# A change to a kernel

A Trainium2 kernel in Tile. Each change is traced through the code before it is run; then its result is given, and at the end why.

## The inputs

From the reference program:

~~~python
D_MODEL = 1024
BATCH = 1
SEQ = 1024
DEPTH = 1
DEC_BATCH = 1
DEC_SEQ = 32
PAST_LEN = 512
CHUNK = 64
D_MIX = D_MODEL
D_CONV = D_MIX // 2
D_RET = D_MIX - D_CONV
N_RET_HEADS = 4
HEAD_DIM = D_RET // N_RET_HEADS
CONV_WIDTH = 31
D_FF = 2816
ROPE_THETA = 10000.0
EPS = 1e-6
D_IN = 2 * D_CONV + 4 * D_RET
kernel_name = "hybrid_conformer_retention_stream_step"
_first_inputs = setup_inputs
_narrow_inputs = setup_inputs
~~~

The reference program's inputs, by name, type and shape:

~~~text
x_prompt: float32 [1, 1024, 1024]
x_sample: float32 [1, 32, 1024]
state_conv: float32 [1, 1, 30, 512]
state_ret: float32 [1, 1, 4, 128, 128]
ffn1_norm_pre: float32 [1, 1024]
ffn1_w_gate: float32 [1, 1024, 2816]
ffn1_w_up: float32 [1, 1024, 2816]
ffn1_w_down: float32 [1, 2816, 1024]
ffn1_norm_post: float32 [1, 1024]
mix_norm_pre: float32 [1, 1024]
w_in: float32 [1, 1024, 3072]
conv_w: float32 [1, 31, 512]
conv_b: float32 [1, 512]
conv_ln_g: float32 [1, 512]
conv_ln_b: float32 [1, 512]
ret_gn_g: float32 [1, 512]
w_out: float32 [1, 1024, 1024]
mix_norm_post: float32 [1, 1024]
ffn2_norm_pre: float32 [1, 1024]
ffn2_w_gate: float32 [1, 1024, 2816]
ffn2_w_up: float32 [1, 1024, 2816]
ffn2_w_down: float32 [1, 2816, 1024]
ffn2_norm_post: float32 [1, 1024]
~~~

## The kernel

This version passes the check below.

~~~python
import heapq
from contextlib import ExitStack
import numpy as np
import concourse.bass as bass
import concourse.tile as tile
from concourse import mybir
from concourse._compat import with_exitstack
F32 = mybir.dt.float32
F32R = mybir.dt.float32r
AF = mybir.ActivationFunctionType
ALU = mybir.AluOpType
P = 128
D = 1024
KD = D // P
FF = 2816
NF = FF // P
NP = NF // 2
TS = 32
TP = 1024
T = TS + TP
PAST = 512
Q = 264
HT = 2 * Q
GAP = 30
NCV = 4
CW = 31
H = 4
EPS = 1e-6
GAMMA = [1.0 - 2.0 ** (-5 - h) for h in range(H)]
NG, GW = 6, 88
RCH = [[(0, TS), (32, 124), (156, 124), (280, 124), (404, 124)],
       [(0, 106), (106, 106), (212, 106), (318, 105), (423, 105)]]
DBLK = [(0, 1), (1, 2), (3, 2), (5, 2), (7, 4)]
VEC = {}
_o = 0
for _n, _w in (("f1pre", 8), ("f1post", 8), ("mpre", 8), ("mpost", 8), ("f2pre", 8), ("f2post", 8),
               ("cw", NCV * CW), ("cb", NCV), ("lg", NCV), ("lb", NCV), ("gn", H), ("zc", H), ("ex", H)):
    VEC[_n] = _o
    _o += _w
NVEC = _o
WBUFS = 7
FBUFS = 4
TAP_STEP = 1.0
RET_DELAY = (6.0, 11.0, 4.0, 5.0)
SPREAD = 5.0
NORM_DELAY = (2.0, 3.0)
BEGIN_DELAY = 14.0
SPILL_STEP = (1.4, 2.8, 5.6, 9.0)
POST_STEP = 3.0
MAKE_STEP = (4.5, 9.0)
KEEP_DELAY = 5.0
NEXT_DELAY = (16.0, 3.0)
MM_US = 0.124
@with_exitstack
def layer_kernel(ctx: ExitStack, tc: tile.TileContext, a: dict, o: dict):
    nc = tc.nc
    PS = bass.MemoryType.PSUM
    cst = ctx.enter_context(tc.tile_pool(name="cst", bufs=1))
    tp = ctx.enter_context(tc.tile_pool(name="tp", bufs=8))
    wp = ctx.enter_context(tc.tile_pool(name="wp", bufs=WBUFS))
    fp = ctx.enter_context(tc.tile_pool(name="fp", bufs=FBUFS))
    sml = ctx.enter_context(tc.tile_pool(name="sml", bufs=2))
    psm = ctx.enter_context(tc.tile_pool(name="psm", bufs=1, space=PS))
    pss = ctx.enter_context(tc.tile_pool(name="pss", bufs=2, space=PS))
    drm = ctx.enter_context(tc.tile_pool(name="drm", bufs=1, space=bass.MemoryType.DRAM))
    vec = cst.tile([P, NVEC], F32, name="vec")
    idn = cst.tile([P, P], F32, name="idn")
    one = cst.tile([P, P], F32, name="one")
    msk = cst.tile([P, P], F32, name="msk")
    mhalf = cst.tile([P, 8], F32, name="mhalf")
    uid = [0]
    def nm(s):
        uid[0] += 1
        return f"{s}_{uid[0]}"
    now = [0.0]
    pend = []
    def at(t, fn):
        uid[0] += 1
        heapq.heappush(pend, (t, uid[0], fn))
    def later(dt, fn):
        at(now[0] + dt, fn)
    def advance(dt):
        now[0] += dt
        while pend and pend[0][0] <= now[0]:
            heapq.heappop(pend)[2]()
    def held(ins):
        if last_mm:
            tc.add_manual_dep(ins.ins, last_mm[0], mybir.DependencyInfo(
                mybir.DependencyClass.NoSync, mybir.DependencyReason.SCHED_ONLY), reason="load")
    def load(out, in_):
        held(nc.sync.dma_start(out=out, in_=in_))
    last_mm = []
    def step():
        t, _, fn = heapq.heappop(pend)
        now[0] = max(now[0], t)
        fn()
    def flush():
        while pend:
            step()
    def col(name, i):
        return vec[:, VEC[name] + i:VEC[name] + i + 1]
    def ftile(s):
        return fp.tile([P, 8, Q], F32, name=nm(s), tag="f")
    def gtile(s):
        return fp.tile([P, 8, Q], F32, name=nm(s), tag="g", bufs=2)
    def flat(x):
        return x.rearrange("p s c -> p (s c)")
    def stt(n, s, tag="st"):
        return pss.tile([P, 512], F32, name=nm(s), tag=tag)[:, :n]
    def split(x, n, dve):
        hi = wp.tile([P, 4 * P], F32R, name=nm("whi"), tag="wh")[:, :n]
        lo = wp.tile([P, 4 * P], F32R, name=nm("wlo"), tag="wl")[:, :n]
        nc.scalar.activation(hi, x[:, :n], AF.Copy)
        (nc.vector if dve else nc.gpsimd).tensor_tensor(lo, x[:, :n], hi, ALU.subtract)
        return hi, lo
    def raw():
        return wp.tile([P, 4 * P], F32, name=nm("raw"), tag="raw", bufs=5)
    def fetch(t, src, i, nk):
        nc.sync.dma_start(out=t.rearrange("p (k c) -> p k c", k=nk), in_=src[:, i])
    def prep(src, nk, kind, dve_lo, late):
        ws = []
        def seven():
            n = nk * P
            w, keep = src if isinstance(src, tuple) else (src, None)
            a11, a12, a21, a22, s2 = (raw()[:, :n] for _ in range(5))
            for t, i in ((a11, 0), (a21, 1), (a22, 2), (a12, 3)):
                fetch(t, w, i, nk)
            yield
            s1 = wp.tile([P, 4 * P], F32, name=nm("s1"), tag="s1", bufs=1)[:, :n]
            v = nc.vector
            v.tensor_tensor(s1, a21, a22, ALU.add)
            v.tensor_tensor(s2, s1, a11, ALU.subtract)
            v.tensor_tensor(a21, a11, a21, ALU.subtract)
            yield
            for p, x in enumerate((a11, s1, a12, s2, a12, a22, a21)):
                if p == 4:
                    v.tensor_tensor(a12, a12, s2, ALU.subtract)
                if keep and p in (0, 2, 5):
                    pair = []
                    for from_, t in zip(keep, ("wh", "wl")):
                        y = wp.tile([P, 4 * P], F32R, name=nm("w" + t), tag=t)
                        load(y.bitcast(F32), from_[:, (0, None, 1, None, None, 3)[p]])
                        pair.append(y)
                    ws.append(tuple(pair))
                else:
                    ws.append(split(x, n, p in dve_lo))
                yield
        def packed():
            n = nk * P
            per = 4 // nk
            r = [raw() for _ in range((6 + per) // per)]
            a11, s1, a12, s2, s4, a22, s3 = (r[p // per][:, p % per * n:p % per * n + n] for p in range(7))
            for t, i in ((a11, 0), (s3, 1), (a22, 2), (a12, 3)):
                fetch(t, src, i, nk)
            yield
            v = nc.vector
            v.tensor_tensor(s1, s3, a22, ALU.add)
            v.tensor_tensor(s2, s1, a11, ALU.subtract)
            v.tensor_tensor(s4, a12, s2, ALU.subtract)
            v.tensor_tensor(s3, a11, s3, ALU.subtract)
            yield
            for p, x in enumerate(r):
                m = min(per, 7 - p * per) * n
                hi, lo = split(x, m, p in dve_lo)
                ws.extend((hi[:, o:o + n], lo[:, o:o + n]) for o in range(0, m, n))
                yield
        def plain():
            n = nk * P
            w, kept = src if isinstance(src, tuple) else (src, ())
            t = []
            def get():
                t.append(raw()[:, :n])
                fetch(t[-1], w, (0, 3, 1, 2)[len(t) - 1], nk)
            for p in range(3 if late else 4):
                get()
            yield
            yield
            for p in range(4):
                if len(t) == p:
                    get()
                pair = split(t[p], n, p in dve_lo)
                ws.append(pair)
                for to, x in zip(kept, pair):
                    later(KEEP_DELAY, lambda to=to, x=x, p=p: nc.sync.dma_start(out=to[:, p], in_=x.bitcast(F32)))
                yield
        def ready_made():
            for p in range(4):
                tags = ("wh", "wl") if p < 3 else ("raw", "raw")
                pair = []
                for x, t in zip(src, tags):
                    w = wp.tile([P, 4 * P], F32R, name=nm("w" + t), tag=t, **({"bufs": 5} if t == "raw" else {}))
                    load(w.bitcast(F32), x[:, p])
                    pair.append(w)
                ws.append(tuple(pair))
            yield
        return ws, {"seven": seven, "packed": packed, "plain": plain, "made": ready_made}[kind]()
    made_w, to_make = {}, []
    def kept(name):
        made_w[name] = tuple(drm.tile([P, 4, 4 * P], F32, name=nm("wm")) for _ in range(2))
        return made_w[name]
    def make_later(name, src):
        hi, lo = kept(name)
        to_make.extend((src, hi, lo, q) for q in (0, 1))
    def unit_once(name, src, visit):
        if name in made_w:
            unit(made_w[name], 4, [visit], kind="made")
        else:
            unit((src, kept(name)), 4, [visit], kind="plain")
    def make_weights(dt):
        if to_make:
            later(dt, lambda x=to_make.pop(0): make_pair(*x))
    def make_pair(src, hi, lo, q):
        n = 4 * P
        g = flat(fp.tile([P, 8, Q], F32R, name=nm("mk"), tag="g", bufs=2))
        x, h = g[:, 0:2 * n], g[:, 2 * n:4 * n]
        for i, b in enumerate(((0, 3), (1, 2))[q]):
            load(x[:, i * n:(i + 1) * n].bitcast(F32).rearrange("p (k c) -> p k c", k=4), src[:, b])
        def split2():
            nc.scalar.activation(h, x.bitcast(F32), AF.Copy)
            nc.gpsimd.tensor_tensor(x, x.bitcast(F32), h, ALU.subtract)
        def store():
            for to, v in ((hi, h), (lo, x)):
                nc.sync.dma_start(out=to[:, 2 * q:2 * q + 2], in_=v.bitcast(F32).rearrange("p (a c) -> p a c", a=2))
        later(MAKE_STEP[0], split2)
        later(MAKE_STEP[1], store)
    PART = ((0, 0), (1, 0), (0, 1), (1, 1), (0, 2), (1, 3), (1, 2))
    def differences(b, d):
        v = nc.vector
        v.tensor_tensor(d[:, 0], b[:, 3], b[:, 0], ALU.subtract)
        v.tensor_tensor(d[:, 1], b[:, 2], d[:, 0], ALU.subtract)
        v.tensor_tensor(d[:, 2], b[:, 2], b[:, 3], ALU.subtract)
        v.tensor_tensor(d[:, 3], b[:, 1], d[:, 1], ALU.subtract)
    def ttiles():
        return [tp.tile([P, n, Q], F32R, name=nm(t), tag=t) for t, n in (("tah", 3), ("tal", 3), ("tbh", 4), ("tbl", 4))]
    def seven(t):
        return [(t[2 * a][:, i], t[2 * a + 1][:, i]) for a, i in PART]
    def tbuild(b, d, dst, j, kp):
        t = ttiles()
        nc.scalar.activation(t[0], b[:, 0:3], AF.Copy)
        nc.vector.tensor_tensor(t[1], b[:, 0:3], t[0], ALU.subtract)
        def rest():
            differences(b, d)
            nc.scalar.activation(t[2], d, AF.Copy)
            nc.vector.tensor_tensor(t[3], d, t[2], ALU.subtract)
            dst[j][kp] = seven(t)
        return t, rest
    def tplain(b, dst, j, kp):
        hi = tp.tile([P, 4, Q], F32R, name=nm("tbh"), tag="tbh")
        lo = tp.tile([P, 4, Q], F32R, name=nm("tbl"), tag="tbl")
        nc.scalar.activation(hi, b, AF.Copy)
        nc.vector.tensor_tensor(lo, b, hi, ALU.subtract)
        dst[j][kp] = four(hi, lo)
    def four(hi, lo):
        return [(hi[:, i], lo[:, i]) for i in (0, 3, 1, 2)]
    def pieces(f):
        return f[:, 0:4:3], f[:, 1:3]
    def bank(s, bufs):
        return psm.tile([P, 512], F32, name=nm(s), tag=s, bufs=bufs)[:, :Q]
    def ready(tj, nk):
        while len(tj) < nk or None in [tj.get(k) for k in range(nk)]:
            step()
    def visit_plain(ws, tj, nk, evict, after, between, early=False):
        blocks = [(m, s) for m in (0, 1) for s in (0, 1)]
        def part(m, s, k, ps):
            w = slice(k * P, (k + 1) * P)
            for i in (0, 1):
                (wh, wl), (xh, xl) = ws[2 * m + i], tj[k][2 * i + s]
                for n, (l, r) in enumerate(((wh, xh), (wh, xl), (wl, xh))):
                    mm = nc.tensor.matmul(ps, l[:, w], r, start=k == 0 and i == 0 and n == 0,
                                          stop=k == nk - 1 and i == 1 and n == 2)
            last_mm[:] = [mm.ins.name]
            advance(6 * MM_US)
        def out(m, s):
            return bank(*(("px", 2) if s == 0 else ("py", 1) if m else ("pz", 1)))
        if early:
            ps = {}
            for k in range(nk):
                while k not in tj:
                    step()
                for b in blocks:
                    if k == 0:
                        ps[b] = out(*b)
                    part(*b, k, ps[b])
                between()
            for b in blocks:
                evict(*b, ps[b])
        else:
            ready(tj, nk)
            for b in blocks:
                ps = out(*b)
                for k in range(nk):
                    part(*b, k, ps)
                between()
                evict(*b, ps)
        after()
    def visit(ws, tj, nk, dst, acc, after, between):
        ready(tj, nk)
        def first(to, ps):
            if acc:
                nc.vector.tensor_tensor(to, to, ps, ALU.add)
            else:
                nc.scalar.activation(to, ps, AF.Copy)
        def add(to, ps):
            nc.vector.tensor_tensor(to, to, ps, ALU.add)
        def product(p, ps, start):
            for k in range(nk):
                w = slice(k * P, (k + 1) * P)
                (wh, wl), (xh, xl) = ws[p], tj[k][p]
                for i, (l, r) in enumerate(((wh, xh), (wh, xl), (wl, xh))):
                    mm = nc.tensor.matmul(ps, l[:, w], r, start=start and k == 0 and i == 0,
                                          stop=k == nk - 1 and i == 2, skip_group_check=True)
                last_mm[:] = [mm.ins.name]
                advance(3 * MM_US)
            between()
        x = bank("px", 2)
        product(0, x, True)
        first(dst[0], x)
        z = bank("pz", 1)
        product(1, z, True)
        first(dst[3], z)
        y = bank("py", 1)
        product(2, y, True)
        add(dst[0], y)
        product(3, x, False)
        first(dst[1], x)
        product(4, z, False)
        add(dst[1], z)
        y = bank("py", 1)
        product(5, y, True)
        first(dst[2], y)
        product(6, x, False)
        add(dst[3], x)
        add(dst[2], x)
        after()
    program = []
    def unit(src, nk, visits, dve_lo=(), kind="seven"):
        program.append((src, nk, visits, dve_lo, kind))
    trickle = []
    def run(opening):
        made = [prep(s, nk, kind, dl, n > 0 and program[n - 1][4] == "made") for n, (s, nk, _, dl, kind) in enumerate(program)]
        made.append(([], iter(())))
        next(made[0][1])
        opening()
        for _ in made[0][1]:
            pass
        next(made[1][1])
        for n, (src, nk, visits, _, kind) in enumerate(program):
            ws = made[n][0]
            nxt = made[n + 1][1]
            each = 4 if kind in ("plain", "made") else 7
            total = each * len(visits)
            if n + 1 < len(program):
                nkind = program[n + 1][4]
                pieces_ = {"seven": 7, "packed": (7 * program[n + 1][1] + 3) // 4, "plain": 4, "made": 1}[nkind]
                if nkind == kind == "seven":
                    plan = [max(0, total - 8 - (total > 7) * 3)] + [total - 7 + i for i in range(7)]
                else:
                    plan = [0] + [total - 1 - (pieces_ - 1 - i) * max(1, min(2, (total - 1) // pieces_)) for i in range(pieces_)]
            else:
                plan = []
            count = [0]
            def between():
                i = count[0]
                count[0] += 1
                for _ in range(plan.count(i)):
                    next(nxt, None)
                while trickle and trickle[0][0] <= now[0]:
                    trickle.pop(0)[1]()
            for before, tj, dst, acc, after in visits:
                if before:
                    before()
                if kind in ("plain", "made"):
                    visit_plain(ws, tj, nk, dst, after, between, acc)
                else:
                    visit(ws, tj, nk, dst(), acc, after, between)
            for _ in nxt:
                pass
            if n + 2 < len(program):
                next(made[n + 2][1])
            made[n] = None
    class Norm:
        def __init__(self, n, hold=False):
            self.n, self.got, self.hold = n, 0, hold
        def add(self, x, dt=0.0, sq=None):
            def first(sq=sq):
                if sq is None:
                    sq = fp.tile([P, 4, Q], F32, name=nm("sq"), tag="sq", bufs=1)
                nc.scalar.activation(sq, x, AF.Square)
                a, b = sq[:, 0:4:2], sq[:, 1:4:2]
                if self.got:
                    nc.vector.tensor_tensor(self.ss, self.ss, a, ALU.add)
                    nc.vector.tensor_tensor(self.ss, self.ss, b, ALU.add)
                else:
                    self.ss = fp.tile([P, 2, Q], F32, name=nm("ss"), tag="ss", bufs=2)
                    nc.vector.tensor_tensor(self.ss, a, b, ALU.add)
                self.got += 1
            if dt:
                later(dt, first)
            else:
                first()
        def finish(self, inv, mul, done, dt=NORM_DELAY):
            def first():
                assert self.got == self.n
                sp = stt(8, "sp")
                for g in range(NG):
                    s, c = divmod(g * GW, Q)
                    mm = nc.tensor.matmul(sp[:GW, g:g + 1], self.ss[:, s, c:c + GW], one[:, 0:1], start=True, stop=True)
                    if self.hold:
                        held(mm)
                v = sml.tile([P, 8], F32, name=nm("v"), tag="v")[:GW, :NG]
                r = sml.tile([P, 8], F32, name=nm("r"), tag="r")
                nc.vector.tensor_scalar(v, sp[:GW, :NG], inv / mul ** 2, EPS / mul ** 2, ALU.mult, ALU.add)
                nc.gpsimd.tensor_tensor(r[:GW, :NG], v, mhalf[:GW, :NG], ALU.pow)
                def second():
                    rb = self.ss
                    for s in range(2):
                        bc = stt(Q, "bc", "op")
                        for c in range(Q // GW):
                            g = s * (Q // GW) + c
                            nc.tensor.matmul(bc[:, c * GW:(c + 1) * GW], r[:GW, g:g + 1].to_broadcast([GW, P]), idn[:GW, :GW],
                                             start=True, stop=True)
                        nc.scalar.activation(rb[:, s], bc, AF.Copy)
                    done(rb)
                later(dt[1], second)
            later(dt[0], first)
    def half(j):
        return slice(j * HT, (j + 1) * HT)
    def two(x):
        return x.rearrange("p (s c) -> p s c", s=2)
    def groups(fs):
        return [f[:, 4 * i:4 * i + 4] for f in fs for i in (0, 1)]
    def pre_norm(j, bs, nrm, g, dst, also=None, plain=False, dt=NORM_DELAY, then=lambda: None, slow=False, keep=None):
        def done(rb):
            if keep is not None:
                keep["rb"] = rb
                later(0.1, lambda: go(rb))
            else:
                go(rb)
        def go(rb):
            if also is not None:
                ex = [tp.tile([P, 4, Q], F32R, name=nm("ex"), tag=t) for t in ("tbh", "tbl")]
            rest = []
            def scaled(kp, b):
                for i, x in enumerate(pieces(b)):
                    nc.vector.scalar_tensor_tensor(x, x, col(g, 2 * kp + i), rb, ALU.mult, ALU.mult)
                if plain:
                    tplain(b, dst, j, kp)
            for kp, b in enumerate(bs):
                if slow:
                    later(SPREAD * kp, lambda kp=kp, b=b: scaled(kp, b))
                    continue
                scaled(kp, b)
                if plain:
                    continue
                if kp % 2 == 0:
                    d = gtile("df")
                t, r = tbuild(b, d[:, 4 * (kp % 2):4 * (kp % 2) + 4], dst, j, kp)
                if also is not None:
                    hi, lo = (x[:, kp] for x in ex)
                    nc.scalar.activation(hi, b[:, 3], AF.Copy)
                    nc.vector.tensor_tensor(lo, b[:, 3], hi, ALU.subtract)
                    r11, r21, r22 = ((t[0][:, i], t[1][:, i]) for i in range(3))
                    also[j][kp] = [r11, (hi, lo), r21, r22]
                    rest.append(r)
                else:
                    r()
            for i, r in enumerate(rest):
                if keep is not None:
                    later(11.0 + 3.0 * i, r)
                else:
                    r()
            then()
        nrm.finish(1.0 / D, 1.0, done, dt)
    def residual(j, res):
        xs = []
        for k in range(KD):
            t = "tah" if k % 2 else "tal"
            xs.append(tp.tile([P, 3, Q], F32, name=nm("xs"), tag=t)[:, 0:2])
            load(flat(xs[k]), res[k, :, half(j)])
        return xs
    def post_norm(j, fs, nrm, xs, g, mul, out, gpre, dst, also=None, plain=False, slow=False):
        def done(rb):
            n2 = Norm(4)
            def pair(kp, b):
                for k, y in zip((2 * kp, 2 * kp + 1), pieces(b)):
                    nc.vector.scalar_tensor_tensor(y, y, col(g, k), rb, ALU.mult, ALU.mult)
                    nc.vector.tensor_tensor(y, y, xs[k], ALU.add)
                    nc.sync.dma_start(out=two(out[k, :, half(j)]), in_=y)
                if gpre is not None:
                    n2.add(b, 1.5 if slow else 2.5)
            for kp, b in enumerate(groups(fs)):
                if slow or gpre is not None:
                    later((SPREAD if slow else 2.5) * kp, lambda kp=kp, b=b: pair(kp, b))
                else:
                    pair(kp, b)
            if gpre is not None:
                pre_norm(j, groups(fs), n2, gpre, dst, also if j == 0 else None, plain,
                         (4 * SPREAD, 4.0) if slow else NEXT_DELAY, slow=slow)
        nrm.finish(1.0 / D, mul, done, (4.0, 4.0) if slow else NORM_DELAY)
    def ffn(xt, wgu, wdn, res, gpost, out, gpre, nxt, lead, first, key):
        hth = drm.tile([NP, 2, P, 7, Q], F32, name=nm("hth"))
        htl = drm.tile([NP, 2, P, 7, Q], F32, name=nm("htl"))
        hb = {}
        def up_unit(fp_, j):
            def gate_dst():
                f = hb[fp_, j] = ftile("h")
                return [f[:, i] for i in (0, 3, 1, 2)]
            def gate_after():
                f = hb[fp_, j]
                nc.scalar.activation(f[:, 0:4], f[:, 0:4], AF.Silu)
            def up_dst():
                f = hb[fp_, j]
                return [f[:, i] for i in (4, 7, 5, 6)]
            def up_after():
                f = hb[fp_, j]
                nc.vector.tensor_tensor(f[:, 0:4], f[:, 0:4], f[:, 4:8], ALU.mult)
                spill()
            def spill():
                f = hb.pop((fp_, j))
                raw4 = fp_ >= DBLK[-1][0]
                hi = fp.tile([P, 8, Q], F32R, name=nm("hh"), tag="g", bufs=2)
                lo = fp.tile([P, 8, Q], F32R, name=nm("hl"), tag="g", bufs=2)
                def part(a, b, o):
                    nc.scalar.activation(hi[:, a:b], f[:, a + o:b + o], AF.Copy)
                    nc.vector.tensor_tensor(lo[:, a:b], f[:, a + o:b + o], hi[:, a:b], ALU.subtract)
                def store():
                    n = 4 if raw4 else 7
                    nc.sync.dma_start(out=hth[fp_, j, :, :n], in_=hi[:, :n].bitcast(F32))
                    nc.sync.dma_start(out=htl[fp_, j, :, :n], in_=lo[:, :n].bitcast(F32))
                if raw4:
                    later(SPILL_STEP[0], lambda: part(0, 4, 0))
                    later(SPILL_STEP[2], store)
                    return
                later(SPILL_STEP[0], lambda: part(0, 3, 0))
                later(SPILL_STEP[1], lambda: differences(f[:, 0:4], f[:, 4:8]))
                later(SPILL_STEP[2], lambda: part(3, 7, 1))
                later(SPILL_STEP[3], store)
            def place(m, s):
                return hb[fp_, j][:, ((0, 3), (1, 2))[m][s]]
            def gate_before():
                hb[fp_, j] = ftile("h")
            raw_x = key == 1 and fp_ == 0
            def gate_evict(m, s, ps):
                if raw_x:
                    while "rb" not in un:
                        step()
                    nc.vector.tensor_tensor(place(m, s), ps, un["rb"][:, s], ALU.mult)
                    ps = place(m, s)
                nc.scalar.activation(place(m, s), ps, AF.Silu)
            def up_evict(m, s, ps):
                if raw_x:
                    nc.vector.tensor_tensor(place(m, s), place(m, s), un["rb"][:, s], ALU.mult)
                nc.vector.tensor_tensor(place(m, s), place(m, s), ps, ALU.mult)
            if j == 0 and fp_ < lead:
                x = un if raw_x else first[j]
                return (gate_before, x, gate_evict, fp_ == 0, lambda: None), (None, x, up_evict, False, spill)
            return (None, xt[j], gate_dst, False, gate_after), (None, xt[j], up_dst, False, up_after)
        for j in (0, 1):
            for f in range(lead):
                for i in (0, 1):
                    if j == 0:
                        unit_once((key, f, i), wgu[f, i], up_unit(f, j)[i])
                    else:
                        unit((wgu[f, i], made_w[key, f, i]), 4, [up_unit(f, j)[i]], (4,))
        for f in range(lead, NP):
            vs = [up_unit(f, j) for j in (0, 1)]
            for i in (0, 1):
                v0, v1 = vs[0][i], vs[1][i]
                if f == NP - 1 and i == 1:
                    v1 = (lambda: build(0, 2, 8.0, 0.0), *v1[1:])
                unit(wgu[f, i], 4, [v0, v1])
        ys = [[], []]
        sums = [None, None]
        xs = [None, None]
        def alloc():
            for j in (0, 1):
                ys[j] += [ftile("ys"), ftile("ys")]
        hts = [[{}, {}] for _ in DBLK]
        def load_t(b, j, k):
            kp = DBLK[b][0] + k
            if b == len(DBLK) - 1:
                t = [tp.tile([P, 4, Q], F32R, name=nm(x), tag=x) for x in ("tbh", "tbl")]
                hts[b][j][k] = four(*t)
                parts = [(t[0], hth, slice(0, 4)), (t[1], htl, slice(0, 4))]
            else:
                t = ttiles()
                hts[b][j][k] = seven(t)
                parts = list(zip(t, (hth, htl, hth, htl), (slice(0, 3), slice(0, 3), slice(3, 7), slice(3, 7))))
            return [lambda x=x, n=n, src=src: load(x.bitcast(F32), src[kp, j, :, n]) for x, src, n in parts]
        def build(b, free, us, wait):
            nk = DBLK[b][1]
            todo = [(j, k) for j in (0, 1) for k in range(nk)]
            n = min(free, len(todo))
            for i, (j, k) in enumerate(todo):
                t = now[0] + (us / n * i if i < n else wait)
                parts = 2 if b == len(DBLK) - 1 else 4
                for q in range(parts):
                    def one(q=q, j=j, k=k):
                        if q == 0:
                            got[b, j, k] = load_t(b, j, k)
                        got[b, j, k][q]()
                    trickle.append((t + (us / n / parts * q if i < n else 0.0), one))
        got = {}
        for b, (k0, nk) in enumerate(DBLK):
            last = b == len(DBLK) - 1
            def dn_visit(m, j, before, b=b, last=last):
                def block(i, s):
                    return ys[j][m // 2][:, 4 * (m % 2) + ((0, 3), (1, 2))[i][s]]
                def dst():
                    return [block(i, s) for i in (0, 1) for s in (0, 1)]
                def evict(i, s, ps):
                    nc.vector.tensor_tensor(block(i, s), block(i, s), ps, ALU.add)
                def after():
                    if last:
                        if m == 0:
                            sums[j] = Norm(4)
                            xs[j] = residual(j, res)
                        sums[j].add(ys[j][m // 2][:, 4 * (m % 2):4 * (m % 2) + 4])
                        if m == 3:
                            post_norm(j, ys[j], sums[j], xs[j], gpost, 0.5, out, gpre, nxt, None, True, j == 1 and gpre is not None)
                return (before, hts[b][j], evict if last else dst, not last and b > 0, after)
            def start(b=b, nk=nk):
                if b == 0:
                    alloc()
                if b + 1 < len(DBLK):
                    us = 21 * nk * MM_US
                    build(b + 1, 8 - 2 * nk, max(5 * us, 16.0), 7 * us)
            def make_first():
                for i in range(len(to_make) if key == 1 else 0):
                    make_weights(1.0 + 7.5 * i)
            src = [wdn[m, :, :, k0:k0 + nk] for m in range(4)]
            if last:
                for j in (0, 1):
                    for m in range(4):
                        unit(src[m], nk, [dn_visit(m, j, make_first if m == j == 0 else None)], (), "plain")
            else:
                for m in range(4):
                    unit(src[m], nk, [dn_visit(m, j, start if m == j == 0 else None) for j in (0, 1)], (), "packed")
    def mixer(xt, wt):
        cd = drm.tile([NCV, P, T], F32, name="cd")
        rd = drm.tile([H, P, T], F32, name="rd")
        sd = drm.tile([H, P, P], F32, name="sd")
        cf = {}
        hf = {}
        U0 = 4 * Q
        S = {}
        turn = {}
        def conv_unit(i, j):
            nu = HT + (CW - 1) * (2 - j)
            def before():
                f = cf[i, j] = ftile("cu")
                u = flat(f)[:, U0:U0 + nu]
                if j == 0:
                    load(u[:, 0:CW - 1], a["sconv"][:, i, :])
                    held(nc.gpsimd.memset(u[:, CW - 1 + TS:2 * (CW - 1) + TS], 0.0))
                else:
                    nc.gpsimd.tensor_copy(u[:, 0:CW - 1], cf[i])
            def evict(m, s, ps):
                f = cf[i, j]
                u = flat(f)[:, U0:U0 + nu]
                if m == 0:
                    nc.scalar.activation(f[:, s], ps, AF.Sigmoid)
                else:
                    o0 = (CW - 1) * (2 - j) + s * Q
                    c0 = TS if j == s == 0 else 0
                    nc.vector.tensor_tensor(u[:, o0 + c0:o0 + Q], f[:, s, c0:], ps[:, c0:], ALU.mult)
                    if c0:
                        nc.vector.tensor_tensor(u[:, CW - 1:CW - 1 + TS], f[:, s, :TS], ps[:, :TS], ALU.mult)
            def after():
                f = cf[i, j]
                x = flat(f)
                u = x[:, U0:U0 + nu]
                if j == 0:
                    nc.sync.dma_start(out=o["convs"][:, i, :], in_=u[:, TS:TS + CW - 1])
                    tl = sml.tile([P, CW - 1], F32, name=nm("tl"), tag=f"tl{i}", bufs=1)
                    nc.gpsimd.tensor_copy(tl, u[:, nu - (CW - 1):])
                    cf[i] = tl
                else:
                    nc.sync.dma_start(out=o["convp"][:, i, :], in_=u[:, nu - (CW - 1):])
                m = nu - (CW - 1)
                cc = x[:, 0:m]
                w = VEC["cw"] + i * CW
                taps.append((i, j, u, cc, m, w, 0))
                if len(taps) == 1:
                    at(now[0], lambda: tap(now[0]))
            return (before, xt[j], evict, False, after)
        taps = []
        def tap(t0):
            i, j, u, cc, m, w, t = taps[0]
            if t == 0:
                nc.vector.tensor_scalar(cc, u[:, 0:m], vec[:, w:w + 1], col("cb", i), ALU.mult, ALU.add)
            else:
                nc.vector.scalar_tensor_tensor(cc, u[:, t:t + m], vec[:, w + t:w + t + 1], cc, ALU.mult, ALU.add)
            if t + 1 < CW:
                taps[0] = (i, j, u, cc, m, w, t + 1)
            else:
                taps.pop(0)
                cf.pop((i, j))
                if j == 0:
                    nc.sync.dma_start(out=cd[i, :, 0:TS], in_=cc[:, 0:TS])
                    nc.sync.dma_start(out=cd[i, :, TS:HT], in_=cc[:, TS + GAP:])
                else:
                    nc.sync.dma_start(out=cd[i, :, half(1)], in_=cc)
                done.add(("c", i, j))
                go_on(j)
            if taps:
                at(t0 + TAP_STEP, lambda: tap(t0 + TAP_STEP))
        done = set()
        def go_on(j):
            if ("x", j) not in done:
                return
            if all(("c", i, j) in done for i in range(NCV)) and ("cn", j) not in done:
                done.add(("cn", j))
                jobs.append(lambda: conv_norm(j))
            if all(("r", h, j) in done for h in range(H)) and ("rb", j) not in done:
                done.add(("rb", j))
                jobs.append(lambda: ret_build(j))
            next_job()
        jobs, busy = [], []
        def next_job():
            if jobs and not busy:
                busy.append(1)
                later(0.5, jobs.pop(0))
        def job_done():
            busy.clear()
            next_job()
        def conv_norm(j):
            f = gtile("cn")
            bs = groups([f])
            cs = [x for b in bs for x in pieces(b)]
            for i in range(NCV):
                load(cs[i], two(cd[i, :, half(j)]))
            s = fp.tile([P, 2, Q], F32, name=nm("cs"), tag="ss", bufs=2)
            for i in range(1, NCV):
                nc.vector.tensor_tensor(s, s if i > 1 else cs[0], cs[i], ALU.add)
            def mean():
                for b in range(2):
                    mb = stt(Q, "mb", "op")
                    nc.tensor.matmul(mb, one, s[:, b], start=True, stop=True)
                    for i in range(NCV):
                        nc.vector.scalar_tensor_tensor(cs[i][:, b], mb, -1.0 / (NCV * P), cs[i][:, b], ALU.mult, ALU.add)
                n2 = Norm(2)
                n2.add(bs[0], 3.0)
                n2.add(bs[1], 4.5)
                n2.finish(1.0 / (NCV * P), 1.0, scale, (7.0, 3.0))
            def scale(rb):
                for i in range(NCV):
                    nc.vector.tensor_tensor(cs[i], cs[i], rb, ALU.mult)
                    nc.scalar.activation(cs[i], cs[i], AF.Silu, scale=col("lg", i), bias=col("lb", i))
                    if i % 2:
                        tplain(bs[i // 2], wt, j, i // 2)
                job_done()
            later(5.0, mean)
        def ret_build(j):
            f = gtile("rf")
            for h in range(H):
                load(pieces(f[:, 4 * (h // 2):4 * (h // 2) + 4])[h % 2], two(rd[h, :, half(j)]))
            for i in (0, 1):
                tplain(f[:, 4 * i:4 * i + 4], wt, j, 2 + i)
            job_done()
        def head_unit(h, j):
            def qk_before():
                hf[h, j] = ftile("hd")
                if h == 0:
                    for x, t in (("cos", "tah"), ("sin", "tal")):
                        hf[x] = tp.tile([P, 3, Q], F32, name=nm(x), tag=t)[:, 0:2]
                        load(hf[x], two(a[x][:, half(j)]))
                hf["sw"] = [tp.tile([P, 3, Q], F32, name=nm("sw"), tag=t)[:, 0:2] for t in ("tah", "tal")]
            def qk_evict(m, s, ps):
                sw = hf["sw"][m][:, s]
                nc.scalar.activation(sw[0:64], ps[64:128], AF.Copy)
                nc.scalar.activation(sw[64:128], ps[0:64], AF.Copy)
                nc.vector.tensor_tensor(hf[h, j][:, 2 * m + s], ps, hf["cos"][:, s], ALU.mult)
            def qk_after():
                f = hf[h, j]
                for m, sw in enumerate(hf["sw"]):
                    t = f[:, 2 * m:2 * m + 2]
                    nc.vector.tensor_tensor(sw, sw, hf["sin"], ALU.mult)
                    nc.vector.tensor_tensor(t, t, sw, ALU.add)
            def vg_evict(m, s, ps):
                nc.scalar.activation(hf[h, j][:, 4 + 2 * m + s], ps, AF.Silu if m else AF.Copy)
            def vg_after():
                f = hf[h, j]
                t = {x: flat(f[:, 2 * i:2 * i + 2]) for i, x in enumerate("qkvg")}
                for c, (r0, L) in enumerate(RCH[j]):
                    retain(h, j, c, r0, L, t)
            return (qk_before, xt[j], qk_evict, False, qk_after), (None, xt[j], vg_evict, False, vg_after)
        def retain(h, j, c, r0, L, t):
            smp = j == 0 and c == 0
            rt = RET_DELAY
            q, k, v = (t[x][:, r0:r0 + L] for x in "qkv")
            def first():
                kvs = stt(3 * P, "kvs")
                kp, vp, sp = kvs[:, 0:P], kvs[:, P:2 * P], kvs[:, 2 * P:2 * P + L]
                nc.tensor.transpose(kp[:L], k, idn)
                nc.tensor.transpose(vp[:L], v, idn)
                nc.tensor.matmul(sp[:L], k, q, start=True, stop=True)
                kt = sml.tile([P, P], F32, name=nm("kt"), tag="kt")
                nc.scalar.activation(kt[:L], kp[:L], AF.Copy, scale=float(GAMMA[h] ** L))
                vt = sml.tile([P, P], F32, name=nm("vt"), tag="vt")
                nc.scalar.activation(vt[:L], vp[:L], AF.Copy, scale=vec[:L, VEC["zc"] + h:VEC["zc"] + h + 1])
                sm = sml.tile([P, P], F32, name=nm("sm"), tag="sm")
                nc.vector.tensor_tensor(sm[:L, :L], sp[:L], msk[:L, :L], ALU.mult)
                later(rt[0], lambda: second(kt, vt, sm))
            def second(kt, vt, sm):
                if smp:
                    R = sml.tile([P, P], F32, name=nm("st0"), tag="S", bufs=3)
                    load(R, a["sret"][:, h, :])
                elif j == 1 and c == 0:
                    R = sml.tile([P, P], F32, name=nm("st1"), tag="S", bufs=3)
                    load(R, sd[h])
                else:
                    R = S.get(h)
                uo = stt(2 * P, "uo", "op")
                up, op = uo[:, 0:P], uo[:, P:2 * P]
                nc.tensor.matmul(up, kt[:L], vt[:L], start=True, stop=True)
                nc.tensor.matmul(op[:L], sm[:L, :L], vt[:L], start=True, stop=R is None)
                if R is not None:
                    nc.tensor.matmul(op[:L], q, R, start=False, stop=True)
                Sn = sml.tile([P, P], F32, name=nm("S"), tag="S", bufs=3)
                if R is None:
                    nc.scalar.activation(Sn, up, AF.Copy)
                else:
                    nc.vector.scalar_tensor_tensor(Sn, R, float(GAMMA[h] ** L), up, ALU.mult, ALU.add)
                if smp:
                    nc.sync.dma_start(out=o["rets"][:, h, :], in_=Sn)
                else:
                    S[h] = Sn
                    if r0 + L == HT:
                        nc.sync.dma_start(out=o["retp"][:, h, :] if j else sd[h], in_=Sn)
                bs = sml.tile([P, 6], F32, name=nm("bs"), tag="bs")
                mv = sml.tile([P, 2], F32, name=nm("mv"), tag="mv")
                nc.vector.bn_stats(bs[:L], op[:L])
                nc.vector.bn_aggr(mv[:L], bs[:L])
                rs = sml.tile([P, 2], F32, name=nm("rs"), tag="rs")
                nc.vector.tensor_scalar(rs[:L, 0:1], mv[:L, 1:2], vec[:L, VEC["ex"] + h:VEC["ex"] + h + 1], None, ALU.add)
                nc.gpsimd.tensor_tensor(rs[:L, 1:2], rs[:L, 0:1], mhalf[:L, 0:1], ALU.pow)
                on = sml.tile([P, P], F32, name=nm("on"), tag="on")
                nc.vector.tensor_scalar(on[:L], op[:L], mv[:L, 0:1], rs[:L, 1:2], ALU.subtract, ALU.mult)
                later(rt[1], lambda: third(on))
            def third(on):
                rp = stt(L, "rp")
                nc.tensor.transpose(rp, on[:L], idn[:L, :L])
                r = t["g"][:, r0:r0 + L]
                nc.vector.scalar_tensor_tensor(r, rp, col("gn", h), r, ALU.mult, ALU.mult)
                if c == len(RCH[j]) - 1:
                    nc.sync.dma_start(out=rd[h, :, half(j)], in_=t["g"])
                    hf.pop((h, j))
                    done.add(("r", h, j))
                    go_on(j)
            at = max(now[0] + rt[2], turn.get(h, 0.0))
            turn[h] = at + rt[3]
            later(at - now[0], first)
        def free(j):
            done.add(("x", j))
            go_on(j)
        return conv_unit, head_unit, free
    def out_proj(wt, res, gpost, out, gpre, nxt, also):
        ys = [[], []]
        sums = [None, None]
        xs = []
        def o_visit(m, j):
            def before():
                if m % 2 == 0:
                    ys[j].append(ftile("ys"))
                if m == j == 0:
                    to_make.extend(to_make2)
                    for i in range(len(to_make)):
                        make_weights(20.0 + 7.0 * i)
            def evict(i, s, ps):
                nc.scalar.activation(ys[j][m // 2][:, 4 * (m % 2) + ((0, 3), (1, 2))[i][s]], ps, AF.Copy)
            def after():
                if m == 0:
                    sums[j] = Norm(4)
                    if j == 0:
                        xs[:] = [residual(0, res), residual(1, res)]
                sums[j].add(ys[j][m // 2][:, 4 * (m % 2):4 * (m % 2) + 4])
                if m == 3:
                    post_norm(j, ys[j], sums[j], xs[j], gpost, 1.0, out, gpre, nxt, also)
            return (before, wt[j], evict, False, after)
        for j in (0, 1):
            for m in range(4):
                unit_once(("wo", m), a["wo"][m], o_visit(m, j))
    x1 = drm.tile([KD, P, T], F32, name="x1")
    x2 = drm.tile([KD, P, T], F32, name="x2")
    xt = [[{}, {}] for _ in range(4)]
    nc.sync.dma_start(out=vec, in_=a["vec"])
    nc.vector.memset(one, 1.0)
    nc.vector.memset(mhalf, -0.5)
    first = [[{}, {}], [{}, {}]]
    un = {}
    def fetch_x(j, q):
        f = ftile("x")
        for k in range(4):
            to = pieces(f[:, 4 * (k // 2):4 * (k // 2) + 4])[k % 2]
            nc.sync.dma_start(out=to, in_=two(a["x"][4 * q + k, :, half(j)]))
        return f
    inp = [None, None]
    def opening():
        inp[0] = [fetch_x(0, q) for q in (0, 1)]
        nc.sync.dma_start(out=idn, in_=a["idn"])
        at(0.0, lambda: begin(0))
        at(0.0, others)
    def others():
        inp[1] = [fetch_x(1, q) for q in (0, 1)]
        nc.sync.dma_start(out=msk, in_=a["msk"])
    def begin(j):
        bs = groups(inp[j])
        nrm = Norm(4, j == 1)
        if j == 0:
            sq = [gtile("sq"), gtile("sq")]
        for i, b in enumerate(bs):
            if j == 0:
                hi = tp.tile([P, 4, Q], F32R, name=nm("uh"), tag="tbh")
                lo = tp.tile([P, 4, Q], F32R, name=nm("ul"), tag="tbl")
                for n, (x, h, l) in enumerate(zip(pieces(b), pieces(hi), pieces(lo))):
                    g = col("f1pre", 2 * i + n)
                    nc.scalar.activation(h, x, AF.Copy, scale=g)
                    nc.vector.scalar_tensor_tensor(l, x, g, h, ALU.mult, ALU.subtract)
                un[i] = four(hi, lo)
            nrm.add(b, 0.0 if j == 0 else 2.0 * i, sq[i // 2][:, 4 * (i % 2):4 * (i % 2) + 4] if j == 0 else None)
        pre_norm(j, bs, nrm, "f1pre", xt[0], first[0] if j == 0 else None, False, (9.5, 2.0) if j == 0 else (12.0, 4.0),
                 (lambda: later(BEGIN_DELAY, lambda: begin(1))) if j == 0 else lambda: None, keep=un if j == 0 else None)
    win = a["win"]
    for x in "h0 c0 c1 h1".split():
        i = int(x[1])
        for u in (i,) if x[0] == "c" else (4 + 2 * i, 5 + 2 * i):
            make_later(("win", u), win[u])
    ffn(xt[0], a["wgu1"], a["wd1"], a["x"], "f1post", x1, "mpre", xt[1], 3, first[0], 1)
    to_make2 = []
    for f in (0, 1):
        for i in (0, 1):
            x = kept((2, f, i))
            to_make2.extend((a["wgu2"][f, i], *x, q) for q in (0, 1))
    conv, head, free = mixer(xt[1], xt[2])
    def cu(i, j):
        unit_once(("win", i), win[i], conv(i, j))
    def hu(h, j):
        for i, v in enumerate(head(h, j)):
            unit_once(("win", 4 + 2 * h + i), win[4 + 2 * h + i], v)
    for j in (0, 1):
        for x in ("h0", "c0", "c1", "h1", "c2", "h2", "c3", "h3") if j == 0 else ("c0", "c1", "h0", "c2", "h1", "c3", "h2", "h3"):
            (cu if x[0] == "c" else hu)(int(x[1]), j)
        src, nk, ((b, tj, dst, acc, after),), dl, pl = program[-1]
        def then(after=after, j=j):
            after()
            free(j)
        program[-1] = (src, nk, [(b, tj, dst, acc, then)], dl, pl)
    out_proj(xt[2], x1, "mpost", x2, "f2pre", xt[3], first[1])
    ffn(xt[3], a["wgu2"], a["wd2"], x2, "f2post", o["y"], None, None, 3, first[1], 2)
    run(opening)
    flush()
def constants():
    half = P // 2
    pos = np.concatenate([np.arange(PAST, PAST + TS), np.arange(TP)]).astype(np.float32)
    inv = (np.float64(10000.0) ** (-np.arange(half) / half)).astype(np.float32)
    ang = (pos[None, :] * inv[:, None]).astype(np.float32).astype(np.float64)
    cos, sin = np.cos(ang), np.sin(ang)
    s = P ** -0.5
    g = np.array(GAMMA)
    i = np.arange(P)
    msk = i[None, :] >= i[:, None]
    zc = s * g[None, :] ** (-(i[:, None] + 1.0))
    ex = EPS * g[None, :] ** (-2.0 * (i[:, None] + 1.0))
    f = lambda v: np.ascontiguousarray(v, dtype=np.float32)
    return dict(
        cos=f(np.concatenate([cos, cos])), sin=f(np.concatenate([-sin, sin])),
        msk=f(msk), idn=f(np.eye(P)),
    ), f(np.concatenate([zc, ex], axis=1))
def kernel(**inputs):
    import concourse.bacc as bacc
    from concourse.bass_utils import run_bass_kernel_spmd
    w = {k: np.asarray(v) for k, v in inputs.items()}
    def blocks(m, pairs):
        t = m.reshape(m.shape[0] // P, P, m.shape[1] // P, P)
        return np.ascontiguousarray(np.stack([
            np.stack([t[0::2, :, c1], t[0::2, :, c2], t[1::2, :, c2], t[1::2, :, c1]], axis=0).transpose(2, 0, 1, 3)
            for c1, c2 in pairs]))
    def cols(v):
        return v.reshape(-1, P).T
    arrays, tails = constants()
    x = np.concatenate([w["x_sample"][0], w["x_prompt"][0]], axis=0)
    arrays["x"] = np.ascontiguousarray(x.T).reshape(KD, P, T)
    even = lambda n: [(2 * i, 2 * i + 1) for i in range(n // 2)]
    for i in ("1", "2"):
        arrays["wgu" + i] = np.stack([blocks(w[f"ffn{i}_w_gate"][0], even(NF)), blocks(w[f"ffn{i}_w_up"][0], even(NF))], axis=1)
        arrays["wd" + i] = blocks(w[f"ffn{i}_w_down"][0], even(KD))
    arrays["win"] = blocks(w["w_in"][0], [(4 + i, i) for i in range(NCV)] + [p for h in range(H) for p in ((8 + h, 12 + h), (16 + h, 20 + h))])
    arrays["wo"] = blocks(w["w_out"][0], even(KD))
    arrays["sconv"] = np.ascontiguousarray(w["state_conv"][0, 0].T.reshape(NCV, P, CW - 1).transpose(1, 0, 2))
    arrays["sret"] = np.ascontiguousarray(w["state_ret"][0, 0].transpose(1, 0, 2))
    arrays["vec"] = np.ascontiguousarray(np.concatenate(
        [cols(w[n][0]) for n in ("ffn1_norm_pre", "ffn1_norm_post", "mix_norm_pre", "mix_norm_post", "ffn2_norm_pre", "ffn2_norm_post")]
        + [w["conv_w"][0].T.reshape(NCV, P, CW).transpose(1, 0, 2).reshape(P, NCV * CW)]
        + [cols(w[n][0]) for n in ("conv_b", "conv_ln_g", "conv_ln_b", "ret_gn_g")] + [tails], axis=1))
    nc = bacc.Bacc("TRN2", target_bir_lowering=False, num_devices=1, dynamic_dma_scratch_size=1024)
    ins = {k: nc.dram_tensor("in_" + k, v.shape, mybir.dt.from_np(v.dtype), kind="ExternalInput").ap() for k, v in arrays.items()}
    shapes = {"y": (KD, P, T), "convp": (P, NCV, CW - 1), "convs": (P, NCV, CW - 1), "retp": (P, H, P), "rets": (P, H, P)}
    outs = {k: nc.dram_tensor("out_" + k, s, F32, kind="ExternalOutput").ap() for k, s in shapes.items()}
    with tile.TileContext(nc, schedule_with_timeline_sim=True) as tc:
        layer_kernel(tc, ins, outs)
    r = run_bass_kernel_spmd(nc, [{"in_" + k: v for k, v in arrays.items()}], core_ids=[0]).results[0]
    y = r["out_y"].reshape(D, T).T
    conv = lambda v: v.transpose(2, 1, 0).reshape(1, 1, CW - 1, NCV * P)
    ret = lambda v: v.transpose(1, 0, 2)[None, None]
    return (np.ascontiguousarray(y[None, TS:]), np.ascontiguousarray(y[None, :TS]), conv(r["out_convp"]), ret(r["out_retp"]),
            conv(r["out_convs"]), ret(r["out_rets"]))
~~~

## The check

Each version is built for the chip and then run in the instruction-level simulator with its race detector on. The run must end, and the outputs must be finite and agree with the reference within bounds. A version can fail by a data race, a semaphore race, a deadlock, NaN or inf, wrong values, a read of memory that it has not written, or a refusal by the build. The simulator fills memory that was never written with NaN and refuses most reads of bytes that still belong to an earlier tile. Tile gives a tile its slot at its first write; tiles of one tag take their slots in the order in which the code first writes them, while other ready work may be reordered; a deadlock over slots is found when the kernel is built.

## Change 1, to the kernel above

~~~diff
--- before.py
+++ after.py
@@ -83,9 +83,9 @@
         now[0] += dt
         while pend and pend[0][0] <= now[0]:
             heapq.heappop(pend)[2]()
-    def held(ins):
-        if last_mm:
-            tc.add_manual_dep(ins.ins, last_mm[0], mybir.DependencyInfo(
+    def held(ins, after=None):
+        if after or last_mm:
+            tc.add_manual_dep(ins.ins, after or last_mm[0], mybir.DependencyInfo(
                 mybir.DependencyClass.NoSync, mybir.DependencyReason.SCHED_ONLY), reason="load")
     def load(out, in_):
         held(nc.sync.dma_start(out=out, in_=in_))
@@ -442,7 +442,9 @@
             rest = []
             def scaled(kp, b):
                 for i, x in enumerate(pieces(b)):
-                    nc.vector.scalar_tensor_tensor(x, x, col(g, 2 * kp + i), rb, ALU.mult, ALU.mult)
+                    ins = nc.vector.scalar_tensor_tensor(x, x, col(g, 2 * kp + i), rb, ALU.mult, ALU.mult)
+                    if keep is not None:
+                        held(ins)
                 if plain:
                     tplain(b, dst, j, kp)
             for kp, b in enumerate(bs):
@@ -544,7 +546,7 @@
                 if raw_x:
                     while "rb" not in un:
                         step()
-                    nc.vector.tensor_tensor(place(m, s), ps, un["rb"][:, s], ALU.mult)
+                    un["evicted"] = nc.vector.tensor_tensor(place(m, s), ps, un["rb"][:, s], ALU.mult).ins.name
                     ps = place(m, s)
                 nc.scalar.activation(place(m, s), ps, AF.Silu)
             def up_evict(m, s, ps):
~~~

### Trace

1. Hunks in order.
 - `held(ins, after=None)`: an optional name replaces `last_mm[0]`; no memory is touched.
 - `scaled`: each `scalar_tensor_tensor` on `x` (pieces of the `inp[0]` tiles, tag "f") goes through `held` when `keep` is set, which is only for `begin(0)`.
 - `gate_evict`: the name of the vector multiply is stored in `un["evicted"]`; operands, the PSUM bank and tile `hb[0,0]` (tag "f") are as before.

2. Is the new signature harmless to old callers? `load`, the memset and the Norm matmul pass one argument, so `after or last_mm[0]` gives the old value. In the changed code no call passes `after`.

3. Can the extra key disturb `un` as a `tj`? `ready` tests `len(tj) < nk` and keys 0 to 3, all set by `begin(0)`. `part` reads `tj[k]` with integer k. "evicted" is written and never read. No fault here.

4. Which matmul does `scaled` get tied to? Unit 0 is the gate with `early` true. `begin(0)` runs at time 0 and calls `finish` with dt (9.5, 2.0). Each `part` advances 6 × 0.124 = 0.744. Thirteen parts give 9.672, where Norm's `first` fires and schedules `second` at 11.672. Part 15 ends at 11.160 and part 16, the last, at 11.904; `second` fires there, `done` sets `un["rb"]` and schedules `go` at 12.004. That exceeds 11.904, so `go` stays pending.

5. Next the four `gate_evict` calls are traced; "rb" is already present, so none steps. Unit 1 (up, not early) starts; `ready` does not step. Its first part, block (0,0), k=0, sets `last_mm` and then advances to 12.648, which pops `go`. All four `scaled` calls therefore depend on M, the last matmul of unit 1's first part. `slow` is false, so none is deferred.

6. What does M need? Its output is `bank("px", 2)`. Unit 0 took px for (0,0) and for (1,0), so both slots are held. M's accumulation group starts the third px tile, which needs one of them released, hence a completed vector multiply in `gate_evict` for (0,0) or (1,0).

7. What does that multiply need? It writes `place(m, s)` in `hb[0,0] = ftile("h")`, tag "f", with FBUFS = 4. Earlier first writes of that tag: `inp[0]`, two tiles in `opening`; `inp[1]`, two tiles in `others`, pending at 0.0 and popped by the first advance. Four slots are full, and h is the fifth tile. The "sq" tiles passed by `begin(0)` are tag "g", so they do not alter this count.

8. Can any of the four be released before the eviction? `inp[0][0]` holds groups 0 and 1; its accessors include `scaled`, `tbuild` and the deferred `r` at +11.0 and +14.0. `inp[0][1]` likewise has `scaled` for groups 2 and 3. `inp[1]` is read by `begin(1)`, scheduled by `then` after `go`, and later consumed by its own normalisation; its f tiles come after those of `inp[0]` anyway. So h cannot get a slot until `scaled` has run on an `inp[0]` tile.

9. Did this already block before the change? There `scaled` needed only `x`, `vec` and `rb`, with nothing from the evictions, so the scheduler could move it ahead of the waiting multiply. For the deferred `r` of groups 0 and 1, tag "tbh" has 8 slots: four `un` tiles, one `ex`, then these two as sixth and seventh, so they fit without any `un` release. The old graph drains.

10. With the change: `scaled` must be scheduled after M; M needs a px slot; px needs the gate multiply; the multiply needs the h slot; the h slot needs `inp[0]` released, which needs `scaled`. The loop is closed. NoSync drops the semaphore but keeps the scheduling order, so the scheduler cannot place `scaled` first.

11. Remaining places: the `scaled` operands are unchanged and legal, and the returned object exposes `.ins` as the memset's does in `held`. No new bytes are read.

12. Forecast: the slot cycle in step 10 is certain from the trace-time clock and does not depend on engine timing. It is met while the scheduler allocates slots, before any simulated value exists. The build is expected to report a deadlock.

Verdict before the run: it deadlocks (chance of passing: 4 in 100).

### Result

The version deadlocked.

~~~text
DeadlockException: Deadlock detected!
Tile px_135_409 (needed by I-410, InstMatmult from kernel.py::269) is waiting for a slot of tag 'px' of pool 'psm' (bufs=2); all of that tag's slots are held by px_102_233, px_106_258.
Tile pz_165_486 (needed by I-487, InstMatmult from kernel.py::269) is waiting for a slot of tag 'pz' of pool 'psm' (bufs=1); all of that tag's slots are held by pz_105_251.
Tile py_175_552 (needed by I-553, InstMatmult from kernel.py::269) is waiting for a slot of tag 'py' of pool 'psm' (bufs=1); all of that tag's slots are held by py_107_265.
Tile h_89_194 (needed by I-393, InstTensorTensor from kernel.py::549) is waiting for a slot of tag 'f' of pool 'fp' (bufs=4); all of that tag's slots are held by x_103_240, x_104_245, x_65_159, x_66_164.
Tile whi_176_585 (needed by I-587, InstActivation from kernel.py::113) is waiting for a slot of tag 'wh' of pool 'wp' (bufs=7); all of that tag's slots are held by whi_108_272, whi_112_308, whi_116_338, whi_127_389, whi_161_480, whi_166_513, whi_171_546.
Tile raw_220_774 (needed by I-775, InstDMACopy from kernel.py::119) is waiting for a slot of tag 'raw' of pool 'wp' (bufs=5); all of that tag's slots are held by raw_134_407, raw_186_593, raw_187_595, raw_188_597, raw_189_599.
If the tiles on a line above must be live at the same time, raise bufs= for their tag or give some of them another tag.
  line 1002, in kernel: with tile.TileContext(nc, schedule_with_timeline_sim=True) as tc:
~~~

## Trying a fix

Steps 4 to 10 found this loop: `I-410` starts `px_135_409` while `px_102_233` and `px_106_258` hold both slots; their evictions (`I-393` is the first) need `h_89_194`, and `x_65_159` and `x_66_164` wait for `scaled`. The hold must name the gate unit's last matmul, which needs no eviction.

~~~diff
--- before.py
+++ after.py
@@ -434,4 +434,5 @@
             if keep is not None:
                 keep["rb"] = rb
+                keep["mm"] = last_mm[0]
                 later(0.1, lambda: go(rb))
             else:
@@ -445,5 +446,5 @@
                     ins = nc.vector.scalar_tensor_tensor(x, x, col(g, 2 * kp + i), rb, ALU.mult, ALU.mult)
                     if keep is not None:
-                        held(ins)
+                        held(ins, keep["mm"])
                 if plain:
                     tplain(b, dst, j, kp)
~~~

`done` runs inside the advance of part 16, so `last_mm` then names the gate unit's final matmul. That unit writes four banks that all have slots and reads only `un` tiles and weights, so it finishes without any `h` tile. Then `scaled` can run and the `inp[0]` tiles can be released. The key "mm" leaves keys 0 to 3 alone. The remaining risk is that the shifted schedule meets another slot wait; data dependencies stay as they were. Chance of passing: 88 in 100.

The patched version passed the check.

The run confirms that the patched version builds and agrees with the reference (it was not run on a chip), not that each hunk was needed alone. The patch cures the fault. It gives up the later point, inside the up unit, at which scaling was held, and `un["evicted"]` stays unread. The hold did not have to name the last matmul of the gate unit: no matmul of that unit waits for an eviction, so an edge to any one of them closes no loop through `h`, and the last is the latest of them.

## Why change 1 failed

A tile takes its slot at its first write, and a NoSync edge still binds the scheduling order; so an instruction that must run before a slot can be released may not be ordered behind work that waits for that slot. Both rules come from how Tile orders and allocates. Before the change `scaled` carried no edge to a matmul, so it could be scheduled ahead of the blocked gate multiply.

On a chip. The build stops while the instructions are being ordered, so no program exists and nothing reaches a chip.

The trace in hindsight. The forecast was right. Steps 4 to 7 and 10 decided it and hold: 13 parts give 9.672, 16 give 11.904 and the next 12.648, so `go` at 12.004 falls in the up unit. Step 8 sets `inp[1]` aside loosely; the firmer ground is `Norm(4, j == 1)`, whose matmuls are held behind a later matmul. The patched version passes with the hold moved to the gate unit's last matmul, which fits a loop closed by the choice of matmul and not by holding `scaled` as such. No second fault showed.

To carry over. When an ordering edge ties an instruction to whichever instruction was traced last, find which one that is at trace time, and check whether it waits, directly or through other work, for a slot that cannot be released until the ordered instruction has run. Here the chain went from a PSUM slot through an eviction to the slot of its output.
